# A change to a kernel

A Trainium2 kernel in Tile for eight cores. Each change is traced through the code before it is run; then its result is given, and at the end why.

## The inputs

From the reference program:

~~~python
D_MODEL = 1024
BATCH = 1
SEQ = 1024
DEPTH = 1
GRID_W = 64
N_META = 16
EPS = 1e-6
NA_HEADS = 8
NA_HEAD_DIM = 64
NA_WIDTH = NA_HEADS * NA_HEAD_DIM
NA_WIN_H = 8
NA_WIN_W = 16
HG_HEADS = 4
HG_DK = 128
HG_DV = 128
HG_KDIM = HG_HEADS * HG_DK
HG_VDIM = HG_HEADS * HG_DV
HG_CHUNK = 16
D_FF = 4 * D_MODEL
IN_SPLIT = (NA_WIDTH, NA_WIDTH, NA_WIDTH,
            HG_KDIM, HG_KDIM, HG_KDIM, HG_VDIM, HG_VDIM,
            D_MODEL, D_MODEL)
IN_COLS = sum(IN_SPLIT)
kernel_name = "hybrid_natten_hgrn2_griffin_block"
_drawn_inputs = setup_float32
def setup_float32(seed: int = 0) -> dict:
    key = jax.random.key(0)
    ks = jax.random.split(key, 14)
    f32 = jnp.float32
    nrm = lambda k, shape, s: jax.random.normal(k, shape, f32) * s
    return {
        "x": nrm(ks[0], (BATCH, SEQ, D_MODEL), 1.0),
        "meta_tokens": nrm(ks[1], (N_META, D_MODEL), 1.0),
        "w_in": nrm(ks[2], (DEPTH, D_MODEL, IN_COLS), D_MODEL ** -0.5),
        "w_na_out": nrm(ks[3], (DEPTH, NA_WIDTH, D_MODEL), NA_WIDTH ** -0.5),
        "w_hg_out": nrm(ks[4], (DEPTH, HG_VDIM, D_MODEL), HG_VDIM ** -0.5),
        "w_o": nrm(ks[5], (DEPTH, D_MODEL, D_MODEL), D_MODEL ** -0.5),
        "w_up": nrm(ks[6], (DEPTH, D_MODEL, D_FF), D_MODEL ** -0.5),
        "w_down": nrm(ks[7], (DEPTH, D_FF, D_MODEL), D_FF ** -0.5),
        "norm_mix": 1.0 + nrm(ks[8], (DEPTH, D_MODEL), 0.05),
        "norm_mlp": 1.0 + nrm(ks[9], (DEPTH, D_MODEL), 0.05),
        "norm_final": 1.0 + nrm(ks[10], (D_MODEL,), 0.05),
        "hg_norm": 1.0 + nrm(ks[11], (DEPTH, HG_VDIM), 0.05),
        "na_rpb": nrm(ks[12], (DEPTH, NA_HEADS, 2 * NA_WIN_H - 1, 2 * NA_WIN_W - 1), 0.1),
        "hg_lb_logits": nrm(ks[13], (2, DEPTH + 1, HG_KDIM), 0.5),
    }
def setup_float32(seed=0):
    import zlib
    import numpy as np
    out = dict(_drawn_inputs(seed))
    spreads = {}
    factors = {'hg_norm': 3.246, 'na_rpb': 8.0, 'hg_lb_logits': 3.418}
    for name, (base, spread) in spreads.items():
        noise = np.random.default_rng([zlib.crc32(name.encode()), seed]).standard_normal(out[name].shape)
        drawn = base * np.exp(spread * noise) if base else spread * noise
        out[name] = __import__('jax').numpy.asarray(drawn.astype(out[name].dtype))
    for name, factor in factors.items():
        out[name] = (out[name] * factor).astype(out[name].dtype)
    return out
def setup_inputs():
    return {k: jnp.asarray(v).astype(jnp.bfloat16) for k, v in setup_float32(0).items()}
~~~

## The kernel

This version passes the check below.

~~~python
import numpy as np
import ml_dtypes
import concourse.bass as bass
from concourse import mybir
AF = mybir.ActivationFunctionType
OP = mybir.AluOpType
AX = mybir.AxisListType
BF = mybir.dt.bfloat16
F32 = mybir.dt.float32
U16 = mybir.dt.uint16
GROUPS = [list(range(8))]
EPS = 1e-6
NEG = -1e30
NSLAB = 11
KT_RANGE = [(0, 4), (0, 4), (0, 5), (1, 6), (2, 7), (3, 8), (4, 8), (4, 8)]
def input_shard_spec():
    return {}
def _tables():
    b = ml_dtypes.bfloat16
    eye = np.eye(128, dtype=np.float32)
    perm = np.stack([eye, eye[::-1]])
    w = np.arange(64)[None, :, None]
    c = np.arange(64)[None, None, :]
    d = np.arange(31)[:, None, None]
    g = np.stack([(w - c + 15 == d), (c - w + 15 == d)]).astype(np.float32).reshape(2, 31, 4096)
    jr = np.zeros((2, 15, 17), np.float32)
    for j in range(15):
        jr[0, j, 1 + j] = 1
        jr[1, 14 - j, 1 + j] = 1
    cm = np.zeros((2, 128, 64), np.float32)
    rm = np.zeros((2, 128, 10), np.float32)
    for dr_ in range(2):
        for a in range(2):
            for cc in range(64):
                cn = cc if dr_ == 0 else 63 - cc
                st = min(max(cn - 8, 0), 48)
                for ww in range(64):
                    wn = ww if dr_ == 0 else 63 - ww
                    if not (st <= wn < st + 16):
                        cm[dr_, a * 64 + cc, ww] = NEG
            for j in range(10):
                dd = (j - 4) - a
                lo, hi = (-4, 3) if dr_ == 0 else (-3, 4)
                if not (lo <= dd <= hi):
                    rm[dr_, a * 64:(a + 1) * 64, j] = NEG
    msk = np.zeros((128, 6, 32), np.uint16)
    s = np.arange(128)[:, None] % 32
    t = np.arange(32)[None, :]
    msk[:, 0] = (s == t)
    for i, h in enumerate((1, 2, 4, 8, 16)):
        msk[:, 1 + i] = (s // (2 * h) == t // (2 * h)) & (s % (2 * h) < h) & (t % (2 * h) >= h)
    small = np.zeros((2, 128, 76), np.float32)
    small[:, :, 0:64] = cm
    small[:, :, 64:74] = rm
    small[0, :, 74] = 1.0
    return perm.astype(b), g.astype(b), jr.astype(b), small.astype(b), msk
def kernel(tc, ins, outs):
    nc = tc.nc
    out = outs[0]
    perm_np, g_np, jr_np, small_np, msk_np = _tables()
    permd = nc.inline_tensor(perm_np, name="c_perm")
    gd = nc.inline_tensor(g_np, name="c_g")
    jrd = nc.inline_tensor(jr_np, name="c_jr")
    smalld = nc.inline_tensor(small_np, name="c_small")
    mskd = nc.inline_tensor(msk_np, name="c_msk")
    pid = nc.partition_id()
    dirv = pid % 2
    hd = pid // 2
    x = ins["x"][0]
    w_in = ins["w_in"][0]
    wv = w_in.rearrange("(k p) f -> p k f", p=128)
    from contextlib import ExitStack
    with ExitStack() as es:
        es.enter_context(tc.manual_schedule(engines={mybir.EngineType.SP, mybir.EngineType.PE}))
        P1 = es.enter_context(tc.sbuf_pool(name="p1", bufs=1))
        slabs = es.enter_context(tc.sbuf_pool(name="slabs", bufs=NSLAB))
        ps = es.enter_context(tc.psum_pool(name="ps", bufs=2))
        early = ExitStack()
        P2 = early.enter_context(tc.sbuf_pool(name="p2", bufs=1))
        wk = early.enter_context(tc.sbuf_pool(name="wk", bufs=2))
        sm = P1
        def psum(shape, dt, tag, bufs):
            return ps.tile(shape, dt, tag=tag, name="ps_" + tag, bufs=bufs)
        def mm_t():
            return psum([128, 512], F32, "mm", 2)
        nhalf = P1.tile([128, 8], F32, name="nhalf")
        nc.gpsimd.memset(nhalf[:], -0.5)
        perm = P1.tile([128, 2, 128], BF, name="perm")
        pd = P1.tile([128, 128], BF, name="pd")
        nc.sync.dma_start(out=pd[:], in_=permd[bass.ds(dirv, 1), :, :].rearrange("o p f -> p (o f)"))
        nc.sync.dma_start(out=perm[:], in_=permd[:, :, :].rearrange("o p f -> p o f"))
        I_, J_ = perm[:, 0, :], perm[:, 1, :]
        dumm = P1.tile([128, 512], BF, name="dumm")
        nc.vector.memset(dumm[:], 0.0)
        warm = P1.tile([128, 1], F32, name="warm")
        nc.scalar.activation(warm[:], nhalf[:, 0:1], AF.Tanh)
        gl = P1.tile([18, 128], BF, name="gl")
        nc.scalar.dma_start(out=gl[0:8, :], in_=ins["norm_mix"][0].rearrange("(k p) -> k p", p=128))
        nc.scalar.dma_start(out=gl[8:16, :], in_=ins["norm_mlp"][0].rearrange("(k p) -> k p", p=128))
        nc.scalar.dma_start(
            out=gl[16:18, :], in_=ins["hg_lb_logits"][bass.ds(dirv, 1), :, bass.ds(hd * 128, 128)].rearrange("o l p -> (o l) p"))
        wp = mm_t()
        for i in range(8):
            nc.tensor.matmul(wp[:], lhsT=dumm[:, 0:128], rhs=dumm[:], start=True, stop=True)
        xt = []
        wz = P2.tile([128, 8, 128], BF, name="wz")
        wq = P2.tile([128, 8, 128], BF, name="wq")
        wvi = P2.tile([128, 8, 192], BF, name="wvi")
        wqk = P2.tile([128, 8, 128], BF, name="wqk")
        xo = P1.tile([128, 1024], BF, name="xo")
        for i in range(8):
            t = P2.tile([128, 1040], BF, tag="big", name="xt", bufs=10)[:, 0:1024]
            nc.sync.dma_start(out=t, in_=x[bass.ds((i + dirv * (7 - 2 * i)) * 128, 128), :])
            xt.append(t)
            if i == 3:
                nc.sync.dma_start(out=wz[:], in_=wv[:, :, bass.ds(2048 + dirv * 512 + hd * 128, 128)])
        nc.sync.dma_start(out=wq[:], in_=wv[:, :, bass.ds(1536 + hd * 128, 128)])
        xm = P2.tile([128, 1040], BF, tag="big", name="xm", bufs=10)[0:16, 0:1024]
        nc.sync.dma_start(out=xm, in_=ins["meta_tokens"][:, :])
        nc.sync.dma_start(out=wvi[:, :, 0:128], in_=wv[:, :, bass.ds(3072 + hd * 128, 128)])
        nc.sync.dma_start(out=wvi[:, :, 128:192], in_=wv[:, :, bass.ds(1024 + pid * 64, 64)])
        nc.sync.dma_start(out=wqk[:, :, 0:64], in_=wv[:, :, bass.ds(pid * 64, 64)])
        nc.sync.dma_start(out=wqk[:, :, 64:128], in_=wv[:, :, bass.ds(512 + pid * 64, 64)])
        nc.sync.dma_start(out=xo[:], in_=x[bass.ds(pid * 128, 128), :])
        small = P1.tile([128, 76], BF, name="small")
        nc.sync.dma_start(out=small[:], in_=smalld[bass.ds(dirv, 1), :, :].rearrange("o p f -> p (o f)"))
        msk = P2.tile([128, 6, 32], U16, name="msk")
        nc.sync.dma_start(out=msk[:], in_=mskd[:, :, :])
        jr = P2.tile([15, 17], BF, name="jr")
        nc.sync.dma_start(out=jr[:], in_=jrd[bass.ds(dirv, 1), :, :].rearrange("o p f -> p (o f)"))
        rpb = P2.tile([15, 31], BF, name="rpb")
        nc.sync.dma_start(out=rpb[:], in_=ins["na_rpb"][0][bass.ds(pid, 1), :, :].rearrange("o p f -> p (o f)"))
        G = P2.tile([31, 64, 64], BF, name="G")
        nc.sync.dma_start(out=G[:], in_=gd[bass.ds(dirv, 1), :, :].rearrange("o p (w c) -> p (o w) c", c=64))
        hgn = P1.tile([128, 512], BF, name="hgn")
        nc.sync.dma_start(out=hgn[:], in_=ins["hg_norm"][0:1, :].to_broadcast([128, 512]))
        gfin = P1.tile([128, 1024], BF, name="gfin")
        nc.sync.dma_start(out=gfin[:], in_=ins["norm_final"][:].unsqueeze(0).to_broadcast([128, 1024]))
        def slab(src, shape):
            t = slabs.tile(shape, BF, tag="slab", name="slab", bufs=NSLAB)
            nc.sync.dma_start(out=t[:], in_=src)
            return t
        wg = [None] * 5
        def wg_slab(j):
            wg[j] = slab(wv[:, :, 3584 + 512 * j: 4096 + 512 * j], [128, 8, 512])
        wg_slab(0)
        wg_slab(3)
        wg_slab(4)
        whg = slab(ins["w_hg_out"][0].rearrange("(k p) f -> p k f", p=128), [128, 4, 1024])
        wg_slab(1)
        wg_slab(2)
        wna = slab(ins["w_na_out"][0].rearrange("(k p) f -> p k f", p=128), [128, 4, 1024])
        wov = ins["w_o"][0].rearrange("(k p) f -> p k f", p=128)
        wo = [slab(wov[:, 4 * j:4 * j + 4, :], [128, 4, 1024]) for j in range(2)]
        wuv = ins["w_up"][0].rearrange("(k p) f -> p k f", p=128)
        wup = [slab(wuv[:, :, 512 * j:512 * j + 512], [128, 8, 512]) for j in range(8)]
        wdv = ins["w_down"][0].rearrange("(k p) f -> p k f", p=128)
        wdn = [slab(wdv[:, 4 * j:4 * j + 4, :], [128, 4, 1024]) for j in range(3)]
        D = P2.tile([128, 8, 32], BF, name="D")
        nc.gpsimd.memset(D[:], 0.0)
        VI = P2.tile([128, 8, 193], BF, name="VI")
        nc.gpsimd.memset(VI[:, :, 192:193], 1.0)
        VIm = P2.tile([16, 193], BF, name="VIm")
        nc.gpsimd.memset(VIm[:, 192:193], 1.0)
        glT = P1.tile([128, 18], F32, name="glT")
        tp0 = psum([128, 18], BF, "tp", 1)
        nc.tensor.transpose(tp0[:], gl[:], perm[:18, 0, :18])
        nc.vector.tensor_copy(glT[:], tp0[:])
        gmix, gmlp, lg = glT[:, 0:8], glT[:, 8:16], glT[:, 16:18]
        aT = P2.tile([128, 8, 1040], BF, name="aT")
        def rstd_of(ms, n, parts, name):
            v = P1.tile([128, 4], F32, tag="ms", name="ms", bufs=4)
            r = P1.tile([128, 4], F32, tag="rs", name="rs", bufs=6)
            nc.gpsimd.tensor_scalar(out=v[:parts, :n], in0=ms, scalar1=EPS, scalar2=None, op0=OP.add)
            nc.gpsimd.tensor_tensor(out=r[:parts, :n], in0=v[:parts, :n], in1=nhalf[:parts, :n], op=OP.pow)
            return r
        def mean_sq(dst, src, parts, on_act):
            junk = wk.tile([128, 1024], BF, tag="junk%d" % on_act, name="junk", bufs=1)
            if on_act:
                nc.scalar.activation(junk[:parts, :], src, AF.Square, scale=1.0 / 32, accum_out=dst)
            else:
                nc.vector.scalar_tensor_tensor(out=junk[:parts, :], in0=src, scalar=1.0 / 1024, in1=src,
                                               op0=OP.mult, op1=OP.mult, accum_out=dst)
        ssqx = P2.tile([128, 9], F32, name="ssqx")
        def x_stat(i):
            mean_sq(ssqx[:, i:i + 1], xt[i], 128, True)
            r = rstd_of(ssqx[:, i:i + 1], 1, 128, "x")
            nc.vector.tensor_scalar(out=xt[i], in0=xt[i], scalar1=r[:, 0:1], scalar2=None, op0=OP.mult)
        def x_pair(g, act):
            p = psum([128, 8, 256], BF, "S", 2)
            for j in range(2):
                for k in range(8):
                    nc.tensor.transpose(p[:, k, j * 128:(j + 1) * 128], xt[2 * g + j][:, k * 128:(k + 1) * 128], pd[:])
            for k in range(8):
                o = aT[:, k, g * 256:(g + 1) * 256]
                if act and k % 2:
                    nc.scalar.activation(o, p[:, k, :], AF.Copy, scale=gmix[:, k:k + 1])
                else:
                    nc.vector.tensor_scalar(out=o, in0=p[:, k, :], scalar1=gmix[:, k:k + 1], scalar2=None, op0=OP.mult)
        def x_meta():
            mean_sq(ssqx[:16, 8:9], xm, 16, True)
            r = rstd_of(ssqx[:16, 8:9], 1, 16, "m")
            nc.gpsimd.tensor_scalar(out=xm, in0=xm, scalar1=r[:16, 0:1], scalar2=None, op0=OP.mult)
            p = psum([128, 8, 16], BF, "tp", 1)
            for k in range(8):
                nc.tensor.transpose(p[:, k, :], xm[:, k * 128:(k + 1) * 128], perm[:16, 0, :16])
            nc.vector.tensor_tensor(out=aT[:, :, 1024:1040], in0=p[:], in1=gmix.unsqueeze(2).to_broadcast([128, 8, 16]), op=OP.mult)
        def own_tokens():
            mean_sq(ssqx[:, 0:1], xo[:], 128, True)
            r = rstd_of(ssqx[:, 0:1], 1, 128, "o")
            nc.gpsimd.tensor_copy(ro[:], r[:, 0:1])
            nc.gpsimd.tensor_scalar(out=hro[:], in0=r[:, 0:1], scalar1=0.5, scalar2=None, op0=OP.mult)
            tp = psum([128, 8, 128], BF, "mm", 2)
            for k in range(8):
                nc.tensor.transpose(tp[:, k, :], xo[:, k * 128:(k + 1) * 128], I_)
                if k < 7:
                    yield 0.06
            nc.vector.tensor_tensor(out=aTo[:], in0=tp[:], in1=gmix.unsqueeze(2).to_broadcast([128, 8, 128]), op=OP.mult)
            yield 0.06
        aTo = P2.tile([128, 8, 128], BF, name="aTo")
        ro = P1.tile([128, 1], F32, name="ro")
        hro = P1.tile([128, 1], F32, name="hro")
        a_c = P2.tile([128, 1], F32, name="a_c")
        na_c = P2.tile([128, 1], F32, name="na_c")
        oma = P2.tile([128, 1], F32, name="oma")
        dl = P2.tile([128, 1], F32, name="dl")
        def gate_consts():
            nc.vector.tensor_tensor(out=dl[:], in0=lg[:, 0:1], in1=lg[:, 1:2], op=OP.subtract)
            nc.scalar.activation(dl[:], dl[:], AF.Tanh, scale=0.5)
            nc.vector.tensor_scalar(out=a_c[:], in0=dl[:], scalar1=-0.25, scalar2=0.25, op0=OP.mult, op1=OP.add)
            nc.vector.tensor_scalar(out=na_c[:], in0=a_c[:], scalar1=-1.0, scalar2=None, op0=OP.mult)
            nc.vector.tensor_scalar(out=oma[:], in0=a_c[:], scalar1=-1.0, scalar2=1.0, op0=OP.mult, op1=OP.add)
        f = P2.tile([128, 1040], F32, name="f")
        K = P2.tile([128, 1040], BF, name="K", tag="big", bufs=10)
        q2 = P2.tile([128, 1024], BF, name="q2", tag="big", bufs=10)
        Q = P2.tile([128, 1024], BF, name="Q", tag="big", bufs=10)
        qT = P2.tile([64, 1024], BF, name="qT", tag="big", bufs=10)
        kT = P2.tile([64, 1040], BF, name="kT", tag="big", bufs=10)
        def proj(p, w, c0, n, o=0):
            for k in range(8):
                nc.tensor.matmul(p[:, o:o + n], lhsT=w[:, k, :], rhs=aT[:, k, c0:c0 + n], start=(k == 0), stop=(k == 7))
        def zfk(p, c0, n):
            sl = slice(c0, c0 + n)
            th = wk.tile([128, 512], F32, tag="th", name="th", bufs=3)
            nc.scalar.activation(th[:, :n], p[:, :n], AF.Tanh, scale=0.5)
            nc.vector.tensor_scalar(out=f[:, sl], in0=th[:, :n], scalar1=a_c[:], scalar2=oma[:], op0=OP.mult, op1=OP.add)
            nc.gpsimd.tensor_scalar(out=K[:, sl], in0=th[:, :n], scalar1=na_c[:], scalar2=a_c[:], op0=OP.mult, op1=OP.add)
        def qfin(p, g):
            sl = slice(g * 512, g * 512 + 512)
            tq = wk.tile([128, 512], F32, tag="th", name="tq", bufs=3)
            nc.scalar.activation(tq[:], p[:], AF.Tanh, scale=0.5)
            nc.vector.scalar_tensor_tensor(out=q2[:, sl], in0=tq[:], scalar=1.0, in1=p[:], op0=OP.add, op1=OP.mult)
            nc.vector.tensor_tensor(out=Q[:, sl], in0=q2[:, sl], in1=f[:, sl], op=OP.mult)
        FQ = []
        def fill(us):
            while us > 0 and FQ:
                try:
                    us -= next(FQ[0])
                except StopIteration:
                    FQ.pop(0)
        def drain(gen):
            for _ in gen:
                pass
        def zmeta():
            p = mm_t()
            proj(p, wz, 1024, 16)
            zfk(p, 1024, 16)
            yield 0.25
        def values(j):
            p = mm_t()
            for tt in range(2):
                for k in range(8):
                    nc.tensor.matmul(p[:, tt * 192:(tt + 1) * 192], lhsT=aT[:, k, (2 * j + tt) * 128:(2 * j + tt + 1) * 128],
                                     rhs=wvi[:, k, :], start=(k == 0), stop=(k == 7))
                    if tt * k < 7:
                        yield 0.1
            nc.scalar.activation(VI[:, 2 * j:2 * j + 2, 0:192], p[:, 0:384].rearrange("p (a b) -> p a b", a=2), AF.Copy)
            yield 0.1
        def values_meta():
            p = mm_t()
            for k in range(8):
                nc.tensor.matmul(p[:16, 0:192], lhsT=aT[:, k, 1024:1040], rhs=wvi[:, k, :], start=(k == 0), stop=(k == 7))
                if k < 7:
                    yield 0.1
            nc.scalar.activation(VIm[:, 0:192], p[:16, 0:192], AF.Copy)
            yield 0.1
        def qk(c0, n):
            p = mm_t()
            for k in range(8):
                nc.tensor.matmul(p[:, :n], lhsT=wqk[:, k, :], rhs=aT[:, k, c0:c0 + n], start=(k == 0), stop=(k == 7))
                if k < 7:
                    yield n / 2000
            if c0 < 1024:
                nc.scalar.activation(qT[:, c0:c0 + n], p[0:64, :n], AF.Copy, scale=0.125)
            nc.scalar.activation(kT[:, c0:c0 + n], p[64:128, :n], AF.Copy)
            yield n / 2000
        def bias_tables():
            p = mm_t()
            nc.tensor.matmul(p[:31, 0:17], lhsT=rpb[:], rhs=jr[:], start=True, stop=True)
            R = P2.tile([31, 17], BF, name="R")
            nc.vector.tensor_copy(R[:], p[:31, 0:17])
            yield 0.5
            tb = psum([128, 64, 16], F32, "S", 2)
            for w_ in range(64):
                for a in range(2):
                    nc.tensor.matmul(tb[64 * a:64 * a + 64, w_, :], lhsT=G[:, w_, :], rhs=R[:, 1 - a:17 - a], start=True, stop=True,
                                     skip_group_check=True)
                if w_ < 63:
                    yield 0.02
            nc.vector.tensor_tensor(out=T2[:], in0=tb[:].rearrange("p w m -> p m w"),
                                    in1=small[:, 0:64].unsqueeze(1).to_broadcast([128, 16, 64]), op=OP.add)
            nc.gpsimd.tensor_tensor(out=T2i[:], in0=T2[:, 3:13, :], in1=small[:, 64:74].unsqueeze(2).to_broadcast([128, 10, 64]), op=OP.add)
            yield 0.02
        T2 = P2.tile([128, 16, 64], BF, name="T2")
        T2i = P2.tile([128, 10, 64], BF, name="T2i")
        A = P2.tile([128, 1040], BF, name="A", tag="big", bufs=10)[:, 0:1024].rearrange("p (a b) -> p a b", a=8)
        nc.gpsimd.memset(A, 0.0)
        Fs = [f] + [P2.tile([128, 1024 >> (l + 1)], F32, name="F%d" % (l + 1)) for l in range(7)]
        tag = ("hg", "tp")
        def small_level(g, rhs, mi):
            pl = psum([128, 4, 32], F32, tag[g], 1)
            for c in range(4):
                for j in range(4):
                    o = g * 512 + c * 128 + 32 * j
                    nc.tensor.matmul(pl[32 * j:32 * j + 32, c, :], lhsT=K[:, o:o + 32], rhs=rhs[:, o:o + 32],
                                     start=True, stop=True, skip_group_check=True)
            return lambda: nc.vector.copy_predicated(D[:, 4 * g:4 * g + 4, :], msk[:, mi, :].unsqueeze(1).to_broadcast([128, 4, 32]), pl[:])
        def level(g, l):
            if l < 0:
                return small_level(g, q2, 0)()
            h = 1 << l
            n = 512 >> l
            cs = slice(4 * g, 4 * g + 4)
            post = None
            if h <= 16:
                post = small_level(g, Q, 1 + l)
            elif h == 32:
                for j in range(4):
                    nc.scalar.activation(A[32 * j:32 * j + 32, cs, 32 * j:32 * j + 32], D[32 * j:32 * j + 32, cs, :], AF.Copy)
                pl = psum([128, 4, 32], F32, tag[g], 1)
                for c in range(4):
                    for b in range(2):
                        o = g * 512 + c * 128 + 64 * b
                        nc.tensor.matmul(pl[64 * b:64 * b + 32, c, :], lhsT=K[:, o:o + 32], rhs=Q[:, o + 32:o + 64],
                                         start=True, stop=True, skip_group_check=True)
                for b in range(2):
                    nc.scalar.activation(A[64 * b:64 * b + 32, cs, 64 * b + 32:64 * b + 64], pl[64 * b:64 * b + 32, :, :], AF.Copy)
            else:
                pl = psum([64, 4, 64], F32, tag[g], 1)
                for c in range(4):
                    o = g * 512 + c * 128
                    nc.tensor.matmul(pl[:, c, :], lhsT=K[:, o:o + 64], rhs=Q[:, o + 64:o + 128],
                                     start=True, stop=True, skip_group_check=True)
                nc.scalar.activation(A[0:64, cs, 64:128], pl[:], AF.Copy)
            nb = 512 // (2 * h)
            sl = slice(g * 512, g * 512 + 512)
            qv = Q[:, sl].rearrange("p (b u h) -> p b u h", u=2, h=h)
            kv = K[:, sl].rearrange("p (b u h) -> p b u h", u=2, h=h)
            fv = Fs[l][:, g * n:g * n + n].rearrange("p (b u) -> p b u", u=2)
            nc.gpsimd.tensor_tensor(out=kv[:, :, 0, :], in0=kv[:, :, 0, :], in1=fv[:, :, 1:2].to_broadcast([128, nb, h]), op=OP.mult)
            nc.vector.tensor_tensor(out=qv[:, :, 1, :], in0=qv[:, :, 1, :], in1=fv[:, :, 0:1].to_broadcast([128, nb, h]), op=OP.mult)
            if post:
                post()
            nc.vector.tensor_tensor(out=Fs[l + 1][:, g * n // 2:g * n // 2 + n // 2], in0=fv[:, :, 0], in1=fv[:, :, 1], op=OP.mult)
        def meta_state():
            fm = P2.tile([128, 16], F32, name="fm")
            nc.gpsimd.tensor_copy(fm[:], f[:, 1024:1040])
            n = 16
            for l in range(4):
                h = 1 << l
                kv = K[:, 1024:1040].rearrange("p (b u h) -> p b u h", u=2, h=h)
                fv = fm[:, 0:n].rearrange("p (b u) -> p b u", u=2)
                nc.gpsimd.tensor_tensor(out=kv[:, :, 0, :], in0=kv[:, :, 0, :], in1=fv[:, :, 1:2].to_broadcast([128, n // 2, h]), op=OP.mult)
                if l < 3:
                    fn = P2.tile([128, n // 2], F32, name="fm%d" % l)
                    nc.gpsimd.tensor_tensor(out=fn[:], in0=fv[:, :, 0], in1=fv[:, :, 1], op=OP.mult)
                    fm = fn
                    n //= 2
        S = [P2.tile([128, 128], F32, name="S%d" % c, tag="Sst", bufs=3) for c in range(1)]
        Sb = [P2.tile([128, 128], BF, name="Sb%d" % c) for c in range(8)]
        KTm = P2.tile([16, 128], BF, name="KTm")
        flag = P2.tile([128, 1], F32, name="flag")
        KT = P2.tile([128, 1040], BF, name="KT", tag="big", bufs=10)[:, 0:1024].rearrange("p (a b) -> p a b", a=8)
        def state0():
            tp = psum([128, 128], BF, "mm", 2)
            nc.tensor.transpose(tp[:16, :], K[:, 1024:1040], I_)
            nc.vector.tensor_copy(KTm[:], tp[:16, :])
            nc.vector.tensor_copy(flag[:], small[:, 74:75])
            yield 0.3
            p = mm_t()
            nc.tensor.matmul(p[:, 0:128], lhsT=KTm[:], rhs=VIm[:, 0:128], start=True, stop=True)
            nc.vector.tensor_scalar(out=S[0][:], in0=p[:, 0:128], scalar1=flag[:], scalar2=None, op0=OP.mult)
            nc.scalar.activation(Sb[0][:], S[0][:], AF.Copy)
            yield 0.1
        def kt(g):
            tp = psum([128, 4, 128], BF, "mm", 2)
            for c in range(4):
                nc.tensor.transpose(tp[:, c, :], K[:, g * 512 + c * 128:g * 512 + (c + 1) * 128], I_)
            nc.vector.tensor_copy(KT[:, 4 * g:4 * g + 4, :], tp[:])
            yield 0.3
        def states(g):
            pl = psum([128, 4, 128], F32, "mm", 2)
            cs = range(4 * g, min(4 * g + 4, 7))
            for c in cs:
                nc.tensor.matmul(pl[:, c % 4, :], lhsT=KT[:, c, :], rhs=VI[:, c, 0:128], start=True, stop=True, skip_group_check=True)
            for c in cs:
                S.append(P2.tile([128, 128], F32, name="S%d" % (c + 1), tag="Sst", bufs=3))
                nc.vector.scalar_tensor_tensor(out=S[c + 1][:], in0=S[c][:], scalar=Fs[7][:, c:c + 1], in1=pl[:, c % 4, :],
                                               op0=OP.mult, op1=OP.add)
                nc.scalar.activation(Sb[c + 1][:], S[c + 1][:], AF.Copy)
            yield 0.3
        shg = P1.tile([128, 8, 128], BF, name="shg")
        def scan_out(g):
            p = psum([128, 4, 128], F32, "mm", 2)
            for j in range(4):
                c = 4 * g + j
                nc.tensor.matmul(p[:, j, :], lhsT=A[:, c, :], rhs=VI[:, c, 0:128], start=True, stop=False, skip_group_check=True)
                nc.tensor.matmul(p[:, j, :], lhsT=Q[:, c * 128:(c + 1) * 128], rhs=Sb[c][:], start=False, stop=True, skip_group_check=True)
                if j < 3:
                    yield 0.14
            for j in range(4):
                c = 4 * g + j
                slot = c + dirv * (7 - 2 * c)
                nc.vector.tensor_copy(shg[:, bass.ds(slot, 1), :], p[:, j:j + 1, :])
            yield 0.14
        sna = P1.tile([128, 8, 64], BF, name="sna")
        at = {}
        def att_a(i):
            t0, t1 = KT_RANGE[i]
            nk = t1 - t0
            wkeys = nk * 128
            sp = psum([128, 1024], F32, "S", 2)
            qs = qT[:, i * 128:(i + 1) * 128]
            tbl = T2i if nk == 5 else T2
            m0 = 0 if nk == 5 else 2 * t0 - 2 * i + 7
            nc.tensor.matmul(sp[:, 0:512], lhsT=I_, rhs=tbl[:, m0:m0 + 8, :], start=True, stop=False, skip_group_check=True)
            nc.tensor.matmul(sp[:, 0:512], lhsT=qs, rhs=kT[:, t0 * 128:t0 * 128 + 512], start=False, stop=True, skip_group_check=True)
            if nk == 5:
                nc.tensor.matmul(sp[:, 512:640], lhsT=I_, rhs=tbl[:, 8:10, :], start=True, stop=False, skip_group_check=True)
                nc.tensor.matmul(sp[:, 512:640], lhsT=qs, rhs=kT[:, t0 * 128 + 512:t0 * 128 + 640], start=False, stop=True, skip_group_check=True)
            nc.tensor.matmul(sp[:, wkeys:wkeys + 16], lhsT=qs, rhs=kT[:, 1024:1040], start=(nk == 4), stop=True, skip_group_check=True)
            nmx = wk.tile([128, 1], F32, tag="nmx", name="nmx", bufs=3)
            nc.vector.tensor_reduce(out=nmx[:], in_=sp[:, 0:wkeys + 16], op=OP.max, axis=AX.X, negate=True)
            pe = wk.tile([128, 656], BF, tag="pe", name="pe", bufs=3)
            nc.scalar.activation(pe[:, 0:wkeys + 16], sp[:, 0:wkeys + 16], AF.Exp, bias=nmx[:])
            at[i] = pe
        def att_b(i):
            t0, t1 = KT_RANGE[i]
            nk = t1 - t0
            wkeys = nk * 128
            pe = at[i]
            bank = psum([128, 1024], BF, tag[i % 2], 1)
            tp = bank[:, 0:768].rearrange("p (a b) -> p a b", a=6)
            for j in range(nk):
                nc.tensor.transpose(tp[:, j, :], pe[:, j * 128:(j + 1) * 128], I_)
            nc.tensor.transpose(tp[:16, nk, :], pe[:, wkeys:wkeys + 16], I_)
            pT = wk.tile([128, 6, 128], BF, tag="pT", name="pT", bufs=2)
            if i % 2 == 0:
                nc.vector.tensor_copy(pT[:, 0:nk, :], tp[:, 0:nk, :])
            else:
                nc.scalar.activation(pT[:, 0:nk, :], tp[:, 0:nk, :], AF.Copy)
            nc.scalar.activation(pT[:16, nk, :], tp[:16, nk, :], AF.Copy)
            at[i] = (pT, bank)
        def att_c(i):
            t0, t1 = KT_RANGE[i]
            nk = t1 - t0
            pT, bank = at[i]
            p = bank[:, 768:1024].bitcast(F32)
            for j in range(nk):
                nc.tensor.matmul(p[:, 0:65], lhsT=pT[:, j, :], rhs=VI[:, t0 + j, 128:193], start=(j == 0), stop=False, skip_group_check=True)
            nc.tensor.matmul(p[:, 0:65], lhsT=pT[:16, nk, :], rhs=VIm[:, 128:193], start=False, stop=True, skip_group_check=True)
            rc = wk.tile([128, 1], F32, tag="rc", name="rc", bufs=3)
            nc.vector.reciprocal(rc[:], p[:, 64:65])
            slot = i + dirv * (7 - 2 * i)
            nc.vector.tensor_scalar(out=sna[:, bass.ds(slot, 1), :], in0=p[:, 0:64].unsqueeze(1), scalar1=rc[:], scalar2=None, op0=OP.mult)
        Gg = P1.tile([128, 512], BF, name="Gg")
        gt = P1.tile([128, 2048], BF, name="gt")
        def gate(j):
            p = mm_t()
            for k in range(8):
                nc.tensor.matmul(p[:], lhsT=aTo[:, k, :], rhs=wg[j][:, k, :], start=(k == 0), stop=(k == 7))
                if k < 7:
                    yield 0.26
            if j == 0:
                tg = wk.tile([128, 512], F32, tag="th", name="tg", bufs=3)
                g2 = wk.tile([128, 512], F32, tag="th", name="g2", bufs=3)
                nc.scalar.activation(tg[:], p[:], AF.Tanh, scale=hro[:])
                nc.vector.scalar_tensor_tensor(out=g2[:], in0=tg[:], scalar=1.0, in1=p[:], op0=OP.add, op1=OP.mult)
                nc.vector.scalar_tensor_tensor(out=Gg[:], in0=g2[:], scalar=ro[:], in1=hgn[:], op0=OP.mult, op1=OP.mult)
            else:
                nc.scalar.activation(gt[:, (j - 1) * 512:j * 512], p[:], AF.Tanh, scale=hro[:])
            yield 0.26
        rna = P1.tile([128, 8, 64], BF, name="rna")
        rhg = P1.tile([128, 8, 128], BF, name="rhg")
        def a2a(dst, src):
            with tc.collective(replica_groups=GROUPS, shared_outs=[dst[:]], sems=1) as cc:
                (recv,) = cc.sems
                inc = cc.remote_dma_broadcast_einops(dst[:], src[:], remote_sem=recv, rearrange="R p S f -> S p R f")
                cc.wait_inc(recv, inc, acquire=[dst[:]])
        ons = []
        def recurrent():
            po = mm_t()
            rv = rhg[:].rearrange("p (h d) f -> p d h f", d=2)
            nc.tensor.matmul(po[:], lhsT=I_, rhs=rv[:, 0, :, :], start=True, stop=False)
            nc.tensor.matmul(po[:], lhsT=J_, rhs=rv[:, 1, :, :], start=False, stop=True)
            ogs = wk.tile([128, 4, 128], F32, name="ogs", tag="th", bufs=3)
            nc.scalar.activation(ogs[:], po[:].rearrange("p (h f) -> p h f", h=4), AF.Square)
            oG = wk.tile([128, 4, 128], F32, name="oG", tag="th", bufs=3)
            nc.vector.tensor_tensor(out=oG[:].rearrange("p h f -> p (h f)"), in0=po[:], in1=Gg[:], op=OP.mult)
            ssq4 = P1.tile([128, 4], F32, name="ssq4")
            nc.vector.tensor_reduce(out=ssq4[:], in_=ogs[:], op=OP.add, axis=AX.X)
            v4 = P1.tile([128, 4], F32, name="v4")
            r4 = P1.tile([128, 4], F32, name="r4")
            nc.gpsimd.tensor_scalar(out=v4[:], in0=ssq4[:], scalar1=16.0 / 512, scalar2=16 * EPS, op0=OP.mult, op1=OP.add)
            nc.gpsimd.tensor_tensor(out=r4[:], in0=v4[:], in1=nhalf[:, 0:4], op=OP.pow)
            on = P2.tile([128, 4, 128], BF, name="on")
            nc.vector.tensor_tensor(out=on[:], in0=oG[:], in1=r4[:, 0:4].unsqueeze(2).to_broadcast([128, 4, 128]), op=OP.mult)
            ons.append(on)
            yield 0.5
        def recurrent2():
            on = ons[0]
            ohT = P2.tile([128, 4, 128], BF, name="ohT")
            tp = psum([128, 4, 128], BF, "mm", 2)
            for k in range(4):
                nc.tensor.transpose(tp[:, k, :], on[:, k, :], I_)
            nc.vector.tensor_copy(ohT[:], tp[:])
            yield 0.25
            for hh in range(2):
                sl = slice(hh * 512, hh * 512 + 512)
                yh = mm_t()
                for k in range(4):
                    nc.tensor.matmul(yh[:], lhsT=ohT[:, k, :], rhs=whg[:, k, sl], start=(k == 0), stop=(k == 3))
                    if k < 3:
                        yield 0.26
                nc.vector.scalar_tensor_tensor(out=m2[:, sl], in0=gt[:, 1024 + hh * 512:1536 + hh * 512], scalar=1.0, in1=yh[:],
                                               op0=OP.add, op1=OP.mult)
                yield 0.26
        m2 = P1.tile([128, 1024], F32, name="m2")
        for i in range(3):
            x_stat(i)
        x_pair(0, False)
        x_stat(3)
        x_stat(4)
        pz = mm_t()
        proj(pz, wz, 0, 256, 0)
        x_pair(1, False)
        x_stat(5)
        gate_consts()
        proj(pz, wz, 256, 256, 256)
        zfk(pz, 0, 512)
        x_stat(6)
        pq = mm_t()
        proj(pq, wq, 0, 256, 0)
        x_pair(2, False)
        x_stat(7)
        proj(pq, wq, 256, 256, 256)
        qfin(pq, 0)
        x_pair(3, True)
        pz = mm_t()
        proj(pz, wz, 512, 256, 0)
        x_meta()
        level(0, -1)
        proj(pz, wz, 768, 256, 256)
        zfk(pz, 512, 512)
        level(0, 0)
        pq = mm_t()
        proj(pq, wq, 512, 256, 0)
        level(0, 1)
        proj(pq, wq, 768, 256, 256)
        qfin(pq, 1)
        FQ += [bias_tables(), values(0), zmeta(), values(1), values_meta(), qk(0, 512), state0(), qk(512, 512), qk(1024, 16),
               values(2), values(3)]
        level(0, 2)
        fill(0.6)
        level(1, -1)
        level(0, 3)
        fill(0.6)
        level(1, 0)
        fill(0.4)
        level(0, 4)
        fill(0.5)
        level(1, 1)
        fill(0.5)
        level(0, 5)
        fill(0.5)
        level(1, 2)
        fill(0.5)
        level(0, 6)
        fill(0.5)
        meta_state()
        for l in range(3, 7):
            level(1, l)
            fill(0.9)
        fill(100)
        FQ += [kt(0), kt(1), states(0), own_tokens(), scan_out(0), states(1), gate(0), scan_out(1)]
        for i in range(9):
            if i < 8:
                att_a(i)
            fill(0.7)
            if i > 0:
                att_b(i - 1)
                fill(0.7)
                att_c(i - 1)
            if i == 2:
                fill(100)
                a2a(rhg, shg)
                FQ += [gate(3), gate(4), recurrent(), gate(1), recurrent2()]
        a2a(rna, sna)
        FQ.append(gate(2))
        fill(100)
        early.close()
        P3 = es.enter_context(tc.sbuf_pool(name="p3", bufs=1, reuse_waits="tile"))
        wk = P3
        for j in range(3, 8):
            t = P3.tile([128, 4, 1024], BF, name="wdn%d" % j)
            nc.sync.dma_start(out=t[:], in_=wdv[:, 4 * j:4 * j + 4, :])
            wdn.append(t)
        onT = P3.tile([128, 4, 128], BF, name="onT")
        p = mm_t()
        pv = p[:].rearrange("p (k t) -> p k t", k=4)
        for r in range(8):
            hh = r % 2
            nc.tensor.matmul(pv[64 * hh:64 * hh + 64, r // 2, :], lhsT=rna[:, r, :], rhs=perm[:, hh, :], start=True, stop=True,
                             skip_group_check=True)
        nc.scalar.activation(onT[:], pv, AF.Copy)
        yn = psum([128, 1024], F32, "S", 2)
        mix = P3.tile([128, 1024], BF, name="mix")
        mixT = P3.tile([128, 8, 128], BF, name="mixT")
        for hh in range(2):
            sl = slice(hh * 512, hh * 512 + 512)
            for k in range(4):
                nc.tensor.matmul(yn[:, sl], lhsT=onT[:, k, :], rhs=wna[:, k, sl], start=(k == 0), stop=(k == 3))
            m1 = P3.tile([128, 512], F32, name="m1", tag="m1", bufs=2)
            nc.vector.scalar_tensor_tensor(out=m1[:], in0=gt[:, sl], scalar=1.0, in1=yn[:, sl], op0=OP.add, op1=OP.mult)
            nc.vector.tensor_tensor(out=mix[:, sl], in0=m1[:], in1=m2[:, sl], op=OP.add)
            tp = psum([128, 4, 128], BF, ("tp", "hg")[hh], 1)
            for k in range(4):
                nc.tensor.transpose(tp[:, k, :], mix[:, (4 * hh + k) * 128:(4 * hh + k + 1) * 128], I_)
            nc.scalar.activation(mixT[:, 4 * hh:4 * hh + 4, :], tp[:], AF.Copy)
        hp = psum([128, 1024], F32, "S", 2)
        for kk in range(2):
            for hh in range(2):
                for k in range(4 * kk, 4 * kk + 4):
                    nc.tensor.matmul(hp[:, hh * 512:hh * 512 + 512], lhsT=mixT[:, k, :], rhs=wo[kk][:, k % 4, hh * 512:hh * 512 + 512],
                                     start=(k == 0), stop=(k == 7))
        hb = P3.tile([128, 1024], BF, name="hb")
        mT = P3.tile([128, 8, 128], BF, name="mT")
        for hh in range(2):
            sl = slice(hh * 512, hh * 512 + 512)
            nc.vector.scalar_tensor_tensor(out=hb[:, sl], in0=hp[:, sl], scalar=0.5, in1=xo[:, sl], op0=OP.mult, op1=OP.add)
            tp = psum([128, 4, 128], BF, ("tp", "hg")[hh], 1)
            for k in range(4):
                nc.tensor.transpose(tp[:, k, :], hb[:, (4 * hh + k) * 128:(4 * hh + k + 1) * 128], I_)
            if hh == 0:
                nc.vector.tensor_tensor(out=mT[:, 0:4, :], in0=tp[:], in1=gmlp[:, 0:4].unsqueeze(2).to_broadcast([128, 4, 128]), op=OP.mult)
            else:
                for k in range(4):
                    if k % 2:
                        nc.scalar.activation(mT[:, 4 + k, :], tp[:, k, :], AF.Copy, scale=gmlp[:, 4 + k:5 + k])
                    else:
                        nc.vector.tensor_scalar(out=mT[:, 4 + k, :], in0=tp[:, k, :], scalar1=gmlp[:, 4 + k:5 + k], scalar2=None, op0=OP.mult)
        h = P3.tile([128, 1024], F32, name="h")
        u2 = P3.tile([128, 32, 128], BF, name="u2")
        hs = P3.tile([128, 2], F32, name="hs")
        r2 = P3.tile([128, 1], F32, name="r2")
        for j in range(8):
            p = mm_t()
            for q in range(4):
                for k in range(8):
                    nc.tensor.matmul(p[:, q * 128:(q + 1) * 128], lhsT=wup[j][:, k, q * 128:(q + 1) * 128], rhs=mT[:, k, :],
                                     start=(k == 0), stop=(k == 7))
            r = P3.tile([128, 512], F32, tag="relu", name="relu", bufs=2)
            nc.scalar.activation(r[:], p[:], AF.Relu)
            nc.vector.tensor_tensor(out=u2[:, 4 * j:4 * j + 4, :].rearrange("p a b -> p (a b)"), in0=r[:], in1=r[:], op=OP.mult)
            if j in (1, 2):
                hh = j - 1
                sl = slice(hh * 512, hh * 512 + 512)
                junk = P3.tile([128, 512], BF, tag="junk", name="junk", bufs=2)
                nc.vector.scalar_tensor_tensor(out=h[:, sl], in0=hp[:, sl], scalar=0.5, in1=xo[:, sl], op0=OP.mult, op1=OP.add)
                nc.scalar.activation(junk[:], h[:, sl], AF.Square, scale=1.0 / 32, accum_out=hs[:, hh:hh + 1])
        nc.vector.tensor_scalar(out=r2[:], in0=hs[:, 0:1], scalar1=hs[:, 1:2], scalar2=EPS, op0=OP.add, op1=OP.add)
        nc.vector.reciprocal(r2[:], r2[:])
        dp = psum([128, 1024], F32, "S", 2)
        h2 = m2
        h2g = P3.tile([128, 512], F32, name="h2g", tag="m1", bufs=2)
        fs = P3.tile([128, 2], F32, name="fs")
        for hh in range(2):
            sl = slice(hh * 512, hh * 512 + 512)
            for j in range(8):
                for q in range(4):
                    nc.tensor.matmul(dp[:, sl], lhsT=u2[:, 4 * j + q, :], rhs=wdn[j][:, q, sl],
                                     start=(j == 0 and q == 0), stop=(j == 7 and q == 3))
            nc.vector.scalar_tensor_tensor(out=h2[:, sl], in0=dp[:, sl], scalar=r2[:], in1=h[:, sl], op0=OP.mult, op1=OP.add)
            junk = P3.tile([128, 512], BF, tag="junk", name="junk", bufs=2)
            nc.scalar.activation(junk[:], h2[:, sl], AF.Square, scale=1.0 / 32, accum_out=fs[:, hh:hh + 1])
            if hh == 0:
                nc.vector.tensor_tensor(out=h2g[:], in0=h2[:, sl], in1=gfin[:, sl], op=OP.mult)
        fv = P3.tile([128, 1], F32, name="fv")
        rf = P3.tile([128, 1], F32, name="rf")
        nc.gpsimd.tensor_scalar(out=fv[:], in0=fs[:, 0:1], scalar1=fs[:, 1:2], scalar2=EPS, op0=OP.add, op1=OP.add)
        nc.gpsimd.tensor_tensor(out=rf[:], in0=fv[:], in1=nhalf[:, 0:1], op=OP.pow)
        fo = P3.tile([128, 1024], BF, name="fo")
        nc.scalar.activation(fo[:, 0:512], h2g[:], AF.Copy, scale=rf[:])
        nc.vector.scalar_tensor_tensor(out=fo[:, 512:1024], in0=h2[:, 512:1024], scalar=rf[:], in1=gfin[:, 512:1024], op0=OP.mult, op1=OP.mult)
        every = P3.tile([128, 8, 1024], BF, name="every")
        with tc.collective(replica_groups=GROUPS, shared_outs=[every[:]], sems=1) as cc:
            (recv,) = cc.sems
            inc = cc.remote_dma_broadcast_einops(every[:], fo[:], remote_sem=recv, repeat="R p f -> S p R f")
            cc.wait_inc(recv, inc, acquire=[every[:]])
        nc.sync.dma_start(out=out[0].rearrange("(r p) f -> p r f", p=128), in_=every[:])
~~~

## The check

Each version is built for the chip and then run in the instruction-level simulator with its race detector on. The run must end, and the outputs must be finite and agree with the reference within bounds. A version can fail by a data race, a semaphore race, a deadlock, NaN or inf, wrong values, a read of memory that it has not written, or a refusal by the build. The simulator fills memory that was never written with NaN and refuses most reads of bytes that still belong to an earlier tile. Tile gives a tile its slot at its first write; tiles of one tag take their slots in the order in which the code first writes them, while other ready work may be reordered; a deadlock over slots is found when the kernel is built.

## Change 1, to the kernel above

~~~diff
--- before.py
+++ after.py
@@ -114,9 +114,15 @@
             xt.append(t)
             if i == 3:
                 nc.sync.dma_start(out=wz[:], in_=wv[:, :, bass.ds(2048 + dirv * 512 + hd * 128, 128)])
+                jr = P2.tile([15, 17], BF, name="jr")
+                nc.sync.dma_start(out=jr[:], in_=jrd[bass.ds(dirv, 1), :, :].rearrange("o p f -> p (o f)"))
+                rpb = P2.tile([15, 31], BF, name="rpb")
+                nc.sync.dma_start(out=rpb[:], in_=ins["na_rpb"][0][bass.ds(pid, 1), :, :].rearrange("o p f -> p (o f)"))
         nc.sync.dma_start(out=wq[:], in_=wv[:, :, bass.ds(1536 + hd * 128, 128)])
         xm = P2.tile([128, 1040], BF, tag="big", name="xm", bufs=10)[0:16, 0:1024]
         nc.sync.dma_start(out=xm, in_=ins["meta_tokens"][:, :])
+        G = P2.tile([31, 64, 64], BF, name="G")
+        nc.sync.dma_start(out=G[:], in_=gd[bass.ds(dirv, 1), :, :].rearrange("o p (w c) -> p (o w) c", c=64))
         nc.sync.dma_start(out=wvi[:, :, 0:128], in_=wv[:, :, bass.ds(3072 + hd * 128, 128)])
         nc.sync.dma_start(out=wvi[:, :, 128:192], in_=wv[:, :, bass.ds(1024 + pid * 64, 64)])
         nc.sync.dma_start(out=wqk[:, :, 0:64], in_=wv[:, :, bass.ds(pid * 64, 64)])
@@ -126,12 +132,6 @@
         nc.sync.dma_start(out=small[:], in_=smalld[bass.ds(dirv, 1), :, :].rearrange("o p f -> p (o f)"))
         msk = P2.tile([128, 6, 32], U16, name="msk")
         nc.sync.dma_start(out=msk[:], in_=mskd[:, :, :])
-        jr = P2.tile([15, 17], BF, name="jr")
-        nc.sync.dma_start(out=jr[:], in_=jrd[bass.ds(dirv, 1), :, :].rearrange("o p f -> p (o f)"))
-        rpb = P2.tile([15, 31], BF, name="rpb")
-        nc.sync.dma_start(out=rpb[:], in_=ins["na_rpb"][0][bass.ds(pid, 1), :, :].rearrange("o p f -> p (o f)"))
-        G = P2.tile([31, 64, 64], BF, name="G")
-        nc.sync.dma_start(out=G[:], in_=gd[bass.ds(dirv, 1), :, :].rearrange("o p (w c) -> p (o w) c", c=64))
         hgn = P1.tile([128, 512], BF, name="hgn")
         nc.sync.dma_start(out=hgn[:], in_=ins["hg_norm"][0:1, :].to_broadcast([128, 512]))
         gfin = P1.tile([128, 1024], BF, name="gfin")
@@ -294,12 +294,12 @@
                 nc.scalar.activation(qT[:, c0:c0 + n], p[0:64, :n], AF.Copy, scale=0.125)
             nc.scalar.activation(kT[:, c0:c0 + n], p[64:128, :n], AF.Copy)
             yield n / 2000
+        R = P2.tile([31, 17], BF, name="R")
+        def bias_rows():
+            p = psum([128, 512], F32, "hg", 1)
+            nc.tensor.matmul(p[:31, 0:17], lhsT=rpb[:], rhs=jr[:], start=True, stop=True)
+            nc.vector.tensor_copy(R[:], p[:31, 0:17])
         def bias_tables():
-            p = mm_t()
-            nc.tensor.matmul(p[:31, 0:17], lhsT=rpb[:], rhs=jr[:], start=True, stop=True)
-            R = P2.tile([31, 17], BF, name="R")
-            nc.vector.tensor_copy(R[:], p[:31, 0:17])
-            yield 0.5
             tb = psum([128, 64, 16], F32, "S", 2)
             for w_ in range(64):
                 for a in range(2):
@@ -455,10 +455,7 @@
                 nc.tensor.transpose(tp[:, j, :], pe[:, j * 128:(j + 1) * 128], I_)
             nc.tensor.transpose(tp[:16, nk, :], pe[:, wkeys:wkeys + 16], I_)
             pT = wk.tile([128, 6, 128], BF, tag="pT", name="pT", bufs=2)
-            if i % 2 == 0:
-                nc.vector.tensor_copy(pT[:, 0:nk, :], tp[:, 0:nk, :])
-            else:
-                nc.scalar.activation(pT[:, 0:nk, :], tp[:, 0:nk, :], AF.Copy)
+            nc.vector.tensor_copy(pT[:, 0:nk, :], tp[:, 0:nk, :])
             nc.scalar.activation(pT[:16, nk, :], tp[:16, nk, :], AF.Copy)
             at[i] = (pT, bank)
         def att_c(i):
@@ -536,26 +533,31 @@
                                                op0=OP.add, op1=OP.mult)
                 yield 0.26
         m2 = P1.tile([128, 1024], F32, name="m2")
-        for i in range(3):
-            x_stat(i)
-        x_pair(0, False)
-        x_stat(3)
-        x_stat(4)
-        pz = mm_t()
-        proj(pz, wz, 0, 256, 0)
-        x_pair(1, False)
-        x_stat(5)
-        gate_consts()
-        proj(pz, wz, 256, 256, 256)
-        zfk(pz, 0, 512)
-        x_stat(6)
-        pq = mm_t()
-        proj(pq, wq, 0, 256, 0)
-        x_pair(2, False)
-        x_stat(7)
-        proj(pq, wq, 256, 256, 256)
-        qfin(pq, 0)
-        x_pair(3, True)
+        def send_hg():
+            a2a(rhg, shg)
+            yield 0.01
+        with tc.manual_schedule():
+            for i in range(4):
+                x_stat(i)
+                if i == 1:
+                    x_pair(0, False)
+            x_pair(1, False)
+            bias_rows()
+            pz = mm_t()
+            proj(pz, wz, 0, 256, 0)
+            proj(pz, wz, 256, 256, 256)
+            for i in range(4, 6):
+                x_stat(i)
+            x_pair(2, False)
+            for i in range(6, 8):
+                x_stat(i)
+            gate_consts()
+            zfk(pz, 0, 512)
+            pq = mm_t()
+            proj(pq, wq, 0, 256, 0)
+            proj(pq, wq, 256, 256, 256)
+            x_pair(3, True)
+            qfin(pq, 0)
         pz = mm_t()
         proj(pz, wz, 512, 256, 0)
         x_meta()
@@ -568,8 +570,8 @@
         level(0, 1)
         proj(pq, wq, 768, 256, 256)
         qfin(pq, 1)
-        FQ += [bias_tables(), values(0), zmeta(), values(1), values_meta(), qk(0, 512), state0(), qk(512, 512), qk(1024, 16),
-               values(2), values(3)]
+        FQ += [bias_tables(), qk(0, 512), qk(512, 512), zmeta(), qk(1024, 16), values(0), values(1), values_meta(),
+               state0(), values(2), values(3)]
         level(0, 2)
         fill(0.6)
         level(1, -1)
@@ -591,23 +593,23 @@
         for l in range(3, 7):
             level(1, l)
             fill(0.9)
-        fill(100)
-        FQ += [kt(0), kt(1), states(0), own_tokens(), scan_out(0), states(1), gate(0), scan_out(1)]
-        for i in range(9):
+        FQ += [kt(0), kt(1), states(0), own_tokens(), scan_out(0), states(1), gate(0), scan_out(1), send_hg(), gate(3), gate(4),
+               recurrent(), gate(1), recurrent2()]
+        for i in range(10):
             if i < 8:
                 att_a(i)
-            fill(0.7)
-            if i > 0:
+            fill(0.8)
+            if 0 < i < 9:
                 att_b(i - 1)
-                fill(0.7)
-                att_c(i - 1)
-            if i == 2:
-                fill(100)
-                a2a(rhg, shg)
-                FQ += [gate(3), gate(4), recurrent(), gate(1), recurrent2()]
+                fill(0.8)
+            if i > 1:
+                att_c(i - 2)
         a2a(rna, sna)
         FQ.append(gate(2))
         fill(100)
+        wp = mm_t()
+        for i in range(6):
+            nc.tensor.matmul(wp[:], lhsT=dumm[:, 0:128], rhs=dumm[:], start=True, stop=True)
         early.close()
         P3 = es.enter_context(tc.sbuf_pool(name="p3", bufs=1, reuse_waits="tile"))
         wk = P3
@@ -630,6 +632,9 @@
             sl = slice(hh * 512, hh * 512 + 512)
             for k in range(4):
                 nc.tensor.matmul(yn[:, sl], lhsT=onT[:, k, :], rhs=wna[:, k, sl], start=(k == 0), stop=(k == 3))
+        hp = psum([128, 1024], F32, "S", 2)
+        for hh in range(2):
+            sl = slice(hh * 512, hh * 512 + 512)
             m1 = P3.tile([128, 512], F32, name="m1", tag="m1", bufs=2)
             nc.vector.scalar_tensor_tensor(out=m1[:], in0=gt[:, sl], scalar=1.0, in1=yn[:, sl], op0=OP.add, op1=OP.mult)
             nc.vector.tensor_tensor(out=mix[:, sl], in0=m1[:], in1=m2[:, sl], op=OP.add)
@@ -637,12 +642,15 @@
             for k in range(4):
                 nc.tensor.transpose(tp[:, k, :], mix[:, (4 * hh + k) * 128:(4 * hh + k + 1) * 128], I_)
             nc.scalar.activation(mixT[:, 4 * hh:4 * hh + 4, :], tp[:], AF.Copy)
-        hp = psum([128, 1024], F32, "S", 2)
-        for kk in range(2):
-            for hh in range(2):
-                for k in range(4 * kk, 4 * kk + 4):
-                    nc.tensor.matmul(hp[:, hh * 512:hh * 512 + 512], lhsT=mixT[:, k, :], rhs=wo[kk][:, k % 4, hh * 512:hh * 512 + 512],
-                                     start=(k == 0), stop=(k == 7))
+            if hh == 0:
+                for h2_ in range(2):
+                    for k in range(4):
+                        nc.tensor.matmul(hp[:, h2_ * 512:h2_ * 512 + 512], lhsT=mixT[:, k, :], rhs=wo[0][:, k, h2_ * 512:h2_ * 512 + 512],
+                                         start=(k == 0), stop=False, skip_group_check=True)
+        for h2_ in range(2):
+            for k in range(4):
+                nc.tensor.matmul(hp[:, h2_ * 512:h2_ * 512 + 512], lhsT=mixT[:, 4 + k, :], rhs=wo[1][:, k, h2_ * 512:h2_ * 512 + 512],
+                                 start=False, stop=(k == 3), skip_group_check=True)
         hb = P3.tile([128, 1024], BF, name="hb")
         mT = P3.tile([128, 8, 128], BF, name="mT")
         for hh in range(2):
~~~

### Trace

1. The diff, hunk by hunk.
   - Loads: `jr`, `rpb` and `G` move earlier on the SP queue. Shapes and tiles are unchanged.
   - `bias_rows`: the row table `R` is made outside `bias_tables`, using PSUM tag "hg" (1 buffer). `bias_tables` loses its `yield 0.5`.
   - `att_b`: the `pT` copy is always on VectorE.
   - Prologue: it is regrouped under a nested `tc.manual_schedule()`. `send_hg` wraps the first exchange as a generator.
   - First `FQ` list: new order `bias_tables, qk, qk, zmeta, qk(1024), values...`.
   - Attention: `fill(100)` before the loop is removed, there are ten trips, and `att_c(i - 2)` lags by one more. Everything goes into one `FQ`.
   - After the loop: six dummy matmuls into an "mm" tile.
   - Tail: `hp` is requested earlier, and the `wo` matmuls are split around the second half of `mix`.

2. Loads. `bias_rows` reads `rpb[:]` and `jr[:]`, both filled by `nc.sync.dma_start` after the fourth `x` load and under the same names. `G` is filled before `bias_tables` reads `G[:, w_, :]`. Closed.

3. Does `bias_rows` put "hg" in a cycle? Its only reader is `nc.vector.tensor_copy(R[:], p[:31, 0:17])`, directly behind it. The next "hg" user is `small_level(0, ...)` in `level(0, -1)`, later in the code. The copy is VectorE reading PSUM, which is legal. Closed.

4. Nested schedule: can program order on every engine block itself?
   - `x_pair(0)` follows `x_stat(0)` and `x_stat(1)`, and needs xt[0] and xt[1] only. `x_pair(1)` follows stats 2 and 3, `x_pair(2)` follows 4 and 5, `x_pair(3)` follows 6 and 7.
   - "S" has 2 buffers. `x_pair(2)` takes the first one, whose readers are the VectorE writes to `aT` already earlier in order.
   - "mm" has 2 buffers: `wp`, then `pz`, then `pq`. `pq` takes the slot of `wp`, which nothing reads after the warm-up.
   - `gate_consts()` precedes `zfk(pz, 0, 512)`, which reads `a_c`, `oma` and `na_c`. `qfin(pq, 0)` reads `f[:, 0:512]`, written by that `zfk`.
   - Tag "big" has 10 slots: eight `xt`, `xm`, and `A` by its memset. `K` then needs a released `xt`. The transposes that release xt[0] stand before `zfk`, and every `xt` is transposed before `qfin`. No cycle is visible.

5. The order of `FQ` decides when `zmeta` is traced. `zmeta` holds the only call `zfk(p, 1024, 16)`, which alone writes `f[:, 1024:1040]` and `K[:, 1024:1040]`. `meta_state()` is called directly, not through `FQ`, and begins with `nc.gpsimd.tensor_copy(fm[:], f[:, 1024:1040])`. Does the queue reach `zmeta` before that call?

6. Costs, then the fills by hand.
   - `bias_tables` now yields 64 times 0.02, or 1.28. Each `qk(.., 512)` yields 8 times 512/2000 = 0.256, or 2.048. The work ahead of `zmeta` is 1.28 + 2.048 + 2.048 = 5.376.
   - The fills before `meta_state()` are 0.6, 0.6, 0.4 and five of 0.5, a sum of 4.1. Each can overshoot by its last step.
   - fill(0.6): about 30 yields of `bias_tables`. fill(0.6): about 60 in total.
   - fill(0.4): 4 yields leave 0.32. The generator ends and `qk(0, 512)` gives 2 yields (0.32 - 0.512 < 0).
   - Each fill(0.5) takes two yields (0.5 - 0.512 < 0). The first three bring `qk(0, 512)` to 4, 6 and 8, its end.
   - The fourth fill(0.5) starts `qk(512, 512)`, 2 yields. The fifth, after `level(0, 6)`, reaches 4 of 8.
   - `meta_state()` comes next. `qk(512, 512)` is half done and `zmeta` has not started. A rounding error of one 0.02 step in the first fills does not change this.

7. For comparison, the earlier order was `bias_tables` 1.78, `values(0)` 16 times 0.1 = 1.6, then `zmeta` 0.25, or 3.63 below 4.1. The old order placed `zmeta` ahead of `meta_state()`; the new one does not.

8. What do the bytes hold? `f` is its own tile in `P2`, `[128, 1040]` F32. `zfk(pz, 0, 512)` and `zfk(pz, 512, 512)` write columns 0 to 1023. Nothing before `meta_state()` writes columns 1024 to 1039. Dependency tracking orders accesses in traced order, so the later `zmeta` write waits behind this read instead of supplying it. GpSimd reads unwritten memory, which the simulator holds as NaN. `kv` in `K[:, 1024:1040]` is equally unwritten when the first multiply reads it.

9. What follows if the run went on? `fill(0.9)` after `level(1, 3)` finishes `qk(512, 512)`; the next one runs `zmeta`, which overwrites `f` and `K` in columns 1024 to 1039 with fresh finite values. The decay products are then missing from `K`, and `state0` transposes these raw keys into `KTm`. The NaN would stay in `fm` and its products, and the output would be finite with a wrong initial state. The unwritten read comes before either symptom.

10. Attention start. The fills of 0.9 finish `qk(512, 512)`; run `zmeta`, `qk(1024, 16)` and 6 yields of `values(0)`; bring `values(0)` to about 15 of 16; and go about halfway into `values(1)`. So `att_a(0)` has `qT`, all of `kT` and `T2`. `att_c(0)` runs on trip 2, after `values(1)` and `values_meta`. Closed.

11. Lag of `att_c`. On trip i, `att_b(i - 1)` takes `tag[(i - 1) % 2]` and `att_c(i - 2)` uses the other bank. `att_b(i)` reuses that bank only after the reads of `att_c(i - 2)`. `pT` has two buffers for two live tiles, and trip 9 runs `att_c(7)` before `a2a(rna, sna)`. Closed.

12. Tail. `hp` and `yn` fill the two "S" slots. Each half of `hp` is one 2 KiB bank with `start=(k == 0)` once, then accumulation with `start=False`. By the Trainium skill's PSUM page, a first matmul clears bits over its own bank only, so the two interleaved groups do not disturb each other. Closed.

13. Weighing. The slot orders show no build cycle. The certain fault, on every schedule, is that `meta_state()` is traced before `zmeta()` and reads `f[:, 1024:1040]` unwritten. NaN on the way or wrong values are the alternative labels for the same fault, and would come later. The forecast is a failure by a read of never-written memory.

Verdict before the run: it reads memory that it has not written, or goes out of bounds (chance of passing: 3 in 100).

### Result

The version read memory that it had not written, or went out of bounds.

~~~text
concourse.bass_interp.WorkerFailure: Worker process crashed during simulation: 1 (exit code 1), 2 (exit code 1), 3 (exit code 1), 4 (exit code 1), 5 (exit code 1), 6 (exit code 1)
Worker 1 raised RuntimeError: Attempt to read data for sbuf tensor f_244 (id: 66) accessed memory that's uninitialized
(The other workers' errors are in this exception's `raised`, and on stderr.)
~~~

## Trying a fix

Steps 5 to 8 found this fault. The message names f_244, which is the tile `f`, and uninitialized is their unwritten `f[:, 1024:1040]`. A repair must trace `zmeta()` within the 4.1 of fills before `meta_state()`; directly behind `bias_tables()` it ends at 1.53.

~~~diff
--- before.py
+++ after.py
@@ -571,5 +571,5 @@
         proj(pq, wq, 768, 256, 256)
         qfin(pq, 1)
-        FQ += [bias_tables(), qk(0, 512), qk(512, 512), zmeta(), qk(1024, 16), values(0), values(1), values_meta(),
+        FQ += [bias_tables(), zmeta(), qk(0, 512), qk(512, 512), qk(1024, 16), values(0), values(1), values_meta(),
                state0(), values(2), values(3)]
         level(0, 2)
~~~

The third fill, 0.4, now ends `bias_tables` and runs `zmeta` whole, well before `meta_state()`; `state0` stays behind it. At `att_a(0)` both long `qk` calls and `qk(1024, 16)` are traced, and `att_c(0)` follows `values(1)` and `values_meta`. The early `zmeta` takes one "mm" and one "th" tile, both with readers directly behind. What remains is a second fault in the reordered attention or tail that the crash hid; none is visible. Chance of passing: 88 in 100.

The patched version passed the check.

The run confirms that with `zmeta()` directly behind `bias_tables()` the unwritten read is gone and no second fault shows; the patched version was not run on a chip. The patch cures the fault by order. It gives up only the place of `zmeta()` behind both long `qk` calls, which now start 0.25 of budget later. Calling `meta_state()` first in `state0()` would be another repair, so the sentence that a repair must trace `zmeta()` within the 4.1 says too much: that holds only while `meta_state()` stays where it is. No hunk was tested alone.

## Why change 1 failed

The rule comes from the code: a generator's instructions exist only once `fill` reaches them, and dependencies follow traced order, so a later write cannot feed an earlier read. Before the change only the sum of yields protected the direct call of `meta_state()`. A chip would be harmed: by the code, `zmeta()` would later overwrite `K[:, 1024:1040]`, and `state0` would use keys without their decay products (not run).

The trace in hindsight. Step 5 says too much in one place: `zfk(p, 1024, 16)` alone writes `f[:, 1024:1040]`, but `meta_state()` also writes parts of `K[:, 1024:1040]` in place. Steps 5 to 8 decided it, and their counts hold when recounted: the halt at four of eight yields of `qk(512, 512)`, and 3.63 for the old order. The message settles the tile and the kind of fault; it does not print the reading instruction. Step 9's finite but wrong state stays not run. Steps 4, 10, 11 and 12 found no fault in the prologue order, the attention lag and the split `hp` groups; those lines also stand in the patched version, which passed. Step 10 relies on the fills alone, and so does the patched version: the yields in front of `values(0)` sum to the same total there.

To carry over. When a change reorders a list of generators that is drained by a cost budget, add up the yields ahead of each producer's last write, its own earlier yields included, and compare them with the budget spent before any direct call that reads its output.
